# A change to a kernel

A Trainium2 kernel in Tile. Each change is traced through the code before it is run; then its result is given, and at the end why.

## The inputs

From the reference program:

~~~python
D_MODEL = 2048
BATCH = 1
SEQ = 512
DEPTH = 1
MEM_LEN = 256
EPS = 1e-6
NEG = -1e30
BIG = 1e30
NSA_HEADS = 8
NSA_KV_HEADS = 2
NSA_GROUP = NSA_HEADS // NSA_KV_HEADS
NSA_DK = 128
NSA_DV = 128
CMP_LEN = 32
CMP_STRIDE = 16
CMP_HIDDEN = 256
SEL_BLOCK = 64
SEL_TOP = 16
WINDOW = 512
NSA_QBLOCK = 64
GLA_HEADS = 4
GLA_DK = 128
GLA_DV = 256
GLA_GATE_RANK = 16
GLA_GATE_NORM = 16.0
GLA_CHUNK = 64
D_MIX = NSA_HEADS * NSA_DV + GLA_HEADS * GLA_DV
MEM_HEADS = 4
MEM_DH = 128
D_FF = -(-8 * D_MODEL // (3 * 256)) * 256
IN_SIZES = (
    NSA_HEADS * NSA_DK,
    NSA_KV_HEADS * NSA_DK, NSA_KV_HEADS * NSA_DV,
    NSA_KV_HEADS * NSA_DK, NSA_KV_HEADS * NSA_DV,
    NSA_KV_HEADS * NSA_DK, NSA_KV_HEADS * NSA_DV,
    3 * NSA_HEADS,
    GLA_HEADS * GLA_DK, GLA_HEADS * GLA_DK,
    GLA_HEADS * GLA_DV,
    GLA_GATE_RANK,
    GLA_HEADS * GLA_DV,
)
D_IN = sum(IN_SIZES)
kernel_name = 'hymba_nsa_gla_alibi_memory_block'
~~~

The reference program's inputs, by name, type and shape:

~~~text
x: float32 [1, 512, 2048]
mem: float32 [1, 256, 2048]
g_mix: float32 [1, 2048]
w_in: float32 [1, 2048, 5672]
b_nsa_gate: float32 [1, 24]
g_q: float32 [1, 128]
g_kc: float32 [1, 128]
g_ks: float32 [1, 128]
g_kw: float32 [1, 128]
pe_k: float32 [1, 32, 128]
pe_v: float32 [1, 32, 128]
w_ck1: float32 [1, 4096, 256]
w_ck2: float32 [1, 256, 128]
w_cv1: float32 [1, 4096, 256]
w_cv2: float32 [1, 256, 128]
g_nsa_out: float32 [1, 128]
w_gk2: float32 [1, 16, 512]
b_gk: float32 [1, 512]
g_gla_out: float32 [1, 256]
w_out: float32 [1, 2048, 2048]
g_cross: float32 [1, 2048]
g_mem: float32 [1, 2048]
w_cq: float32 [1, 2048, 512]
w_ck: float32 [1, 2048, 512]
w_cv: float32 [1, 2048, 512]
g_cq: float32 [1, 128]
g_ck: float32 [1, 128]
w_co: float32 [1, 512, 2048]
g_ffn: float32 [1, 2048]
w_gu: float32 [1, 2048, 11264]
w_down: float32 [1, 5632, 2048]
~~~

## The kernel

This version passes the check below. Parts that the changes do not touch are left out, as marked.

~~~python
import math
from contextlib import ExitStack
import numpy as np
import concourse.bass as bass
import concourse.tile as tile
from concourse import mybir
from concourse._compat import with_exitstack
F32 = mybir.dt.float32
F32R = mybir.dt.float32r
U32 = mybir.dt.uint32
AF = mybir.ActivationFunctionType
OP = mybir.AluOpType
AX = mybir.AxisListType
T = 512
D = 2048
KT = D // 128
MEM = 256
NT = T // 128
D_FF = 5632
NF = D_FF // 128
KP = KT // 2
NB = D_FF // 512
AHEAD = 150
EVICT = 170
NK = NF // 2
NH = 8
GH = 4
GATE_NORM = 16.0
EPS = 1e-6
HEAD_SCALE = 128.0 ** -0.5
LEVELS = (64, 32, 16, 8, 4, 2, 1)
UM = {s: 128 + 128 * n for n, s in enumerate(LEVELS)}
POFF = (0, 128, 384, 768)
PTB = 1
MIX_ORDER = (0, 1, 4, 5, 2, 3, 8, 9, 10, 11, 12, 6, 13, 14, 15, 7)
IN_ORDER = (1, 2, 8, 3, 9, 4, 10, 5, 11, 6, 12, 7, 13)
TOFF = (0, 512, 896, 1152)
W_SUM, W_NORM, W_LEVEL = 3, 2, 2
LAG = 3
SUMS = ((80, 190, 16), (222, 268, 4), (298, 311, 2), (323, 388, 10))
LATE_SUMS = 12
SV = {}
# ... lines 43 to 48 left out
NSV = _n
@with_exitstack
def hybrid_block(ctx: ExitStack, tc: tile.TileContext, x_t, mem_t, sv, cmat, umask, w_a, w_r67, w_v, w_vg, w_v3,
                 w_vsw, w_gk2, w_c1, w_c2, w_out, w_cq, w_ck, w_cv, w_co, w_gu, w_down, y_t):
    nc = tc.nc
    V, S, G, PE = nc.vector, nc.scalar, nc.gpsimd, nc.tensor
    const = ctx.enter_context(tc.tile_pool(name="const", bufs=1))
    held = ExitStack()
    pool_b = held.enter_context(tc.tile_pool(name="sbb", bufs=1))
    first = ExitStack()
    pool = first.enter_context(tc.tile_pool(name="sba", bufs=1, side="right"))
    LATE = {"X", "P", "PH", "PL", "Q", "n", "e", "st", "ss", "sm", "mn", "cf"}
    dram = ctx.enter_context(tc.tile_pool(name="dram", bufs=8, space=bass.MemoryType.DRAM))
    psp = ctx.enter_context(tc.tile_pool(name="ps", bufs=1, space=bass.MemoryType.PSUM))
    def sb(shape, tag, bufs, dt=F32):
        return (pool_b if tag in LATE else pool).tile(shape, dt, name=tag, tag=tag, bufs=bufs)
    def small(tag, bufs):
        return sb([128, 32], tag, bufs)
    def triple(tag):
        return small(tag, 2)[:, :3 * NT].rearrange("p (a i) -> p a i", i=NT)
    for tag, n, bufs in (("wh", 1024, 3), ("wl", 1024, 3), ("w", 1024, 2)):
        sb([128, n], tag, bufs, F32 if tag == "w" else F32R)
    def bank(tag):
        return psp.tile([128, 512], F32, name=tag, tag=tag, bufs={"mm": 3, "s": 2, "t": 2, "o": 1}[tag])
    BUFS = {"X": 32, "KV": 12, "M": 4, "Q": 4, "st": 4, "e": 2, "q1": 2, "n": 3, "on": 3, "rs": 1, "ss": 1}
    def row(tag, dt=F32):
        return sb([128, 512], tag, BUFS[tag], dt)
    last_mm = [None]
    def mm(*args, **kw):
        last_mm[0] = PE.matmul(*args, **kw)
    class Flows:
        def __init__(self):
            self.now, self.live, self.marks = 0, [], []
        def start(self, gen):
            f = [0, gen]
            self.live.append(f)
            self.step(f)
        def step(self, f):
            try:
                f[0] = self.now + next(f[1])
            except StopIteration:
                self.live.remove(f)
        def tick(self):
            self.now += 1
            while self.marks and self.marks[0][0] <= self.now:
                self.marks.pop(0)[1]()
            for f in list(self.live):
                if f[0] <= self.now:
                    self.step(f)
        def until(self, ready):
            while not ready():
                self.tick()
        def drain(self):
            self.until(lambda: not self.live)
    flows = Flows()
    td = [dram.tile([128, 2048], F32, name="td", tag="td", bufs=NK) for kp in range(NK)]
    def add_quarters(j, accumulate):
        dst = [td[i % NK][:, 1024 * (i // NK):1024 * (i // NK) + 1024] for i in (j, j - NK)]
        def go():
            if accumulate:
                i = G.dma_start(dst[0], dst[1] if j >= NK else w_down[1, j], accum_op=OP.add, max_dma_last_dim=2048)
            else:
                i = G.dma_start(dst[0], w_down[0 if j >= NK else 3, j % NK])
            tc.add_manual_dep(i.ins, last_mm[0].ins.name,
                              mybir.DependencyInfo(mybir.DependencyClass.Sync, mybir.DependencyReason.DATA),
                              reason="in its turn")
        return go
# ... lines 116 to 118 left out
    def split(hi, lo, src, gain=None):
        if gain is None:
            return S.copy(hi, src), V.tensor_sub(lo, src, hi)
        return (S.activation(hi, src, AF.Copy, scale=gain),
                V.scalar_tensor_tensor(lo, src, gain, hi, op0=OP.mult, op1=OP.subtract))
    last_cast = [None]
    def split_row(src, gain=None, tag="X"):
        pair = row(tag, F32R), row(tag, F32R)
        last_cast[0] = split(*pair, src, gain)[0]
        return pair
    class Weights:
        def __init__(self, src, cols, cut=1024, ahead=400, raws=(), step=1024):
            self.src, self.cols, self.cut, self.step, self.raws, self.parts = src, cols, cut, step, raws, []
            self.done = False
            if ahead:
                with tc.high_priority(offset=ahead):
                    while len(self.parts) * cut < cols:
                        self.load()
# ... lines 137 to 149 left out
        def __call__(self, a, n):
            if a // self.cut == len(self.parts):
                self.load()
            hi, lo = self.parts[a // self.cut]
            c = a % self.cut
            return hi[:, c:c + n], lo[:, c:c + n]
    def mm3(ps, lhs, rhs, start, stop, again=False):
        mm(ps, lhs[0], rhs[0], start=start, stop=False, skip_group_check=again)
        mm(ps, lhs[0], rhs[1], start=False, stop=False, skip_group_check=again)
        mm(ps, lhs[1], rhs[0], start=False, stop=stop, skip_group_check=again)
    def part(pair, a, n):
        return pair[0][:, a:a + n], pair[1][:, a:a + n]
    held_vecs = const.tile([128, 192], F32, name="vecs")
    vecs = held_vecs[:, :NSV]
    ident = const.tile([128, 128], F32, name="ident")
    cm = pool.tile([128, 640], F32, name="cm")
    nc.sync.dma_start(vecs, sv)
    S.preload_act_table_set("natural_log_exp_and_others")
    ones_r = pool.tile([128, 128], F32R, name="ones_r")
    dist, cdist = cm[:, 0:512], cm[:, 512:640]
    def vec(name, i=0, p=slice(0, 128)):
        a = SV[name][0] + i
        return vecs[p, a:a + 1]
    eps, one = vec("eps"), vec("one")
    ones = pool.tile([128, 64], F32, name="ones")
# ... lines 175 to 185 left out
    def inv_rms(dst, src, n, tmp):
        S.activation(dst, src, AF.Ln, bias=eps, scale=1.0 / n)
        S.activation(dst, dst, AF.Exp, scale=-0.5)
        S.activation(tmp, dst, AF.Square)
        V.scalar_tensor_tensor(tmp, src, n * EPS, tmp, op0=OP.add, op1=OP.mult)
        V.tensor_scalar(tmp, tmp, -0.5 / n, 1.5, op0=OP.mult, op1=OP.add)
        V.tensor_mul(dst, dst, tmp)
    def column_sums(sq, cols=T, tag="n", ps="s", wait=1, ahead=0):
        hi, lo = row(tag, F32R)[:, :cols], row(tag, F32R)[:, :cols]
        with tc.high_priority(offset=ahead):
            split(hi, lo, sq)
        yield wait
        ps = bank(ps)[:, :cols]
        mm(ps, ones_r, hi, start=True, stop=False)
        mm(ps, ones_r, lo, start=False, stop=True)
        return ps
    def token_norm(ss, n, cols=T):
        rs = row("rs")[:, :cols]
        ps = yield from column_sums(ss, cols, ahead=200)
        inv_rms(rs, ps, n, row("n")[:, :cols])
        return rs
    def token_norm_col(ss, n, tiles, more=None):
        ps = bank("s")
        for i in range(tiles):
            mm(ps[:, i:i + 1], ss[:, 128 * i:128 * i + 128], one, start=True, stop=more is None)
            if more is not None:
                mm(ps[:, i:i + 1], more[:, 128 * i:128 * i + 128], one, start=False, stop=True)
        rc = const.tile([128, 8], F32, name="rc", tag="rc", bufs=4)[:, :tiles]
        inv_rms(rc, ps[:, :tiles], n, const.tile([128, 32], F32, name="rt", tag="rt", bufs=1)[:, :tiles])
        return rc
    def head_norm(ps, rs, gain, dst, cols=T):
# ... lines 217 to 221 left out
        sq = row("n")[:, :cols]
# ... lines 223 to 231 left out
    def wide(dt=F32):
        return sb([128, 544], "KS", 4, dt)
    def project(w, src, cols=T, m=128):
        ps = bank("mm")
        for kt in range(len(src)):
            mm3(ps[:m, :cols], w(m * kt, m), src[kt], start=kt == 0, stop=kt == len(src) - 1)
            if kt % (2 * T // cols) == 1:
                flows.tick()
        return ps[:m, :cols]
    def natural(src, lhs, cols, n, before=None, after=None, tags=("mm", "mm", "o", "mm"), fine=False):
        acc = [bank(tags[i]) for i in range(n)]
        for kq in range(4):
# ... lines 244 to 258 left out
    def natural_end(acc, a, b, r, dst):
        out = []
        for i, t in enumerate(acc):
            d = dst(i)
            out.append(d)
            if isinstance(d, tuple):
                split(*d, t[:, a:b], r[:, i:i + 1])
            else:
                S.activation(d, t[:, a:b], AF.Copy, scale=r[:, i:i + 1])
        return out
    def spill(t):
        d = dram.tile([128, 512], F32, name="spill")
        G.dma_start(d, t)
        return d
    xg = []
    ss = row("ss")
    first_x = []
    def load_x(kt):
        xr = row("st")
        with tc.high_priority(offset=0 if kt < 4 else 40 if kt < 8 else 100):
# ... lines 279 to 286 left out
        sq = row("n")
        with tc.high_priority(offset=200 if kt == KT - 1 else -20 if kt < 4 else 0):
            S.activation(sq, xr, AF.Square)
            V.tensor_add(ss, ss, sq)
    def x_ahead(kq):
        while kq and len(xg) < min(4 * kq + 4, KT):
            load_x(len(xg))
        if kq == 3:
            flows.start(x_norm())
    def x_lhs(kt, i):
        if kt == len(xg):
            load_x(kt)
        return part(xg[kt], 128 * i, 128)
    norm = {}
    def x_norm():
        norm["row"] = yield from token_norm(ss, D)
        norm["col"] = token_norm_col(ss, D, NT)
# ... lines 304 to 309 left out
    rc2 = small("rc2", 1)[:, :NT]
# ... lines 311 to 317 left out
    gates = pool.tile([128, NT, 24], F32, name="gates")
    def in_tile(n):
        return project(Weights(w_a[n], 2048), xg)
# ... lines 321 to 332 left out
        S.activation(gates, gates, AF.Exp, scale=-1.0)
        V.tensor_scalar(gates, gates, 1.0, None, op0=OP.add)
# ... lines 335 to 351 left out
    fold = pool.tile([128, 64], F32, name="fold")
# ... lines 353 to 355 left out
    def steps(t, *dims):
        return type(t)(t.tensor, t.offset, [t.ap[0], *dims])
    def block(j):
        a = 128 * (j // 2) if j % 2 else 256 + 128 * (j // 2)
        return slice(a, a + 128)
# ... lines 361 to 366 left out
        S.activation(t1, pz, AF.Abs, bias=b)
        S.activation(t1, t1, AF.Exp, scale=-1.0)
        S.activation(t1, t1, AF.Ln, bias=one)
        la = row("q1")
        V.tensor_scalar(la, pz, b, 0.0, op0=OP.add, op1=OP.min)
# ... lines 372 to 382 left out
        at = sb([128, 1280], "P", 2)
        G.memset(at[:, :512], 0.0)
        diag = at[:, :512].rearrange("p (j i) -> p j i", i=128)
        def place(s, ps):
            if s == 0:
                m = um[0][:, 0:128][:, None, :].to_broadcast([128, NT, 128])
                V.copy_predicated(diag, m, ps.rearrange("p (j i) -> p j i", i=128))
                return
            c = UM[s]
            k = 64 // s
            m = um[c // 512][:, c % 512:c % 512 + 128].rearrange("p (u n s) -> p u n s", u=2, s=s)
            V.copy_predicated(steps(at, (256 + s, 2), (128, 2), (2 * s, k), (1, s)),
                              m[:, :, None].to_broadcast([128, 2, 2, k, s]),
                              steps(ps, (s, 2), (128, 2), (2 * s, k), (1, s)))
        yield 1
        ps = bank("s")
# ... lines 399 to 402 left out
        def level(s, ex):
            def v(t):
                return t.rearrange("p (n t s) -> p n t s", t=2, s=s)
            V.tensor_mul(v(ex)[:, :, 0], v(k)[:, :, 0], v(ex)[:, :, 0])
            if s == 256:
                for a, b in ((256, 384), (384, 256)):
                    V.tensor_mul(ex[:, a:a + 128], q[:, b:b + 128], ex[:, a:a + 128])
            else:
                V.tensor_mul(v(ex)[:, :, 1], v(q)[:, :, 0 if s == 128 else 1], v(ex)[:, :, 1])
            return ex
# ... lines 413 to 461 left out
        before = None
# ... lines 463 to 489 left out
        sq, s1 = row("on"), row("on")
# ... lines 491 to 504 left out
        ps = in_tile(2 * h)
# ... lines 506 to 527 left out
    def compress_unit(acc, which, lu, halves):
        w = Weights(w_c1[which, lu], 2048)
        for l in range(8):
            c = 128 * (l % 4)
            hi, lo = w(256 * l, 256)
            both = (acc[:, :256], halves[l // 4][:, c:c + 128], hi)
            high = (acc[:64, :256], halves[l // 4][:, c:c + 64], lo)
            first, last = lu == 0 and l == 0, lu == 3 and l == 7
            for i, m in enumerate((both, high) if first else (high, both)):
                mm(*m, start=first and i == 0, stop=last and i == 1)
            if l % 4 == 3:
                flows.tick()
# ... lines 540 to 546 left out
        S.activation(h1, pre, AF.Exp, scale=-1.0)
        V.tensor_scalar(h1, h1, 1.0, None, op0=OP.add)
# ... lines 549 to 558 left out
    def short_rows(n):
        us = []
        for kv in range(2):
            ps = in_tile(n + kv)
            u = row("KV")
            V.tensor_mul(u, ps, rs)
            us.append(u)
        return us
# ... lines 567 to 569 left out
    vc = pool.tile([96, 256], F32R, name="vc")
    done = set()
    def finish(gen, name):
        yield from gen
        done.add(name)
# ... lines 575 to 612 left out
    def nsa_head(h, ps):
# ... lines 614 to 617 left out
        sq = row("n")
# ... lines 619 to 629 left out
        V.tensor_scalar(sl, sl, slope, None, op0=OP.mult)
# ... lines 631 to 637 left out
        def coefficients(b):
            V.reciprocal(cf[:, b, :], sm[:, b, :])
            V.tensor_mul(cf[:, b, :], cf[:, b, :], gates[:, :, 3 * h + b])
        pc, pc3 = sb([128, NT, 32], "pc", 1), sb([128, NT, 3, 32], "pc3", 1)
        def visible(i, s):
            V.scalar_tensor_tensor(pc[:, i], cdist[:, 32 * i:32 * i + 32], sl[:, i:i + 1], s, op0=OP.mult, op1=OP.add)
        def weigh_blocks():
            V.tensor_reduce(mn[:, 0, :], pc, axis=AX.X, op=OP.min)
            V.tensor_sub(pc, mn[:, 0, :][:, :, None].to_broadcast([128, NT, 32]), pc)
            V.tensor_mul(pc, pc, sc[:, :, None].to_broadcast([128, NT, 32]))
            S.activation(pc, pc, AF.Exp)
            V.reduce_sum(sm[:, 0, :], pc, axis=AX.X)
            coefficients(0)
            V.tensor_mul(pc3, pc[:, :, None, :].to_broadcast([128, NT, 3, 32]),
                         cf[:, 0, :][:, :, None, None].to_broadcast([128, NT, 3, 32]))
        ps_ = []
        def scale(b):
            coefficients(1 + b)
            for i in range(NT):
                n = 128 * (i + 1)
                pi = ps_[b][:, POFF[i]:POFF[i] + n]
                V.tensor_scalar(pi, pi, cf[:, 1 + b, i:i + 1], None, op0=OP.mult)
# ... lines 660 to 694 left out
        for b in range(2):
            pt = sb([128, 1280], "PH", PTB, F32R), sb([128, 1280], "PL", PTB, F32R)
            def turn(j):
                n = 128 * (NT - j)
                tp = bank("t")
                for i in range(j, NT):
                    PE.transpose(tp[:, 128 * (i - j):128 * (i - j) + 128],
                                 ps_[b][:, POFF[i] + 128 * j:POFF[i] + 128 * j + 128], ident)
                split(*part(pt, TOFF[j], n), tp[:, :n])
            def weigh(j):
                n = 128 * (NT - j)
                mm3(o[:, 128 * j:], part(vsw[j], 256 * b + 128 * kv, 128), part(pt, TOFF[j], n),
                    start=False, stop=b == 1 and j == NT - 1)
# ... lines 708 to 720 left out
        sq = row("on")
# ... lines 722 to 735 left out
    def swish_gate(m, ps):
        t = row("st")
        G.dma_start(t, mix[8 + m])
        r1, e = row("q1"), row("st")
        V.tensor_mul(r1, ps, rs)
        S.activation(e, r1, AF.Exp, scale=-1.0)
        S.activation(e, e, AF.Ln, bias=one)
        S.activation(e, e, AF.Exp, scale=-1.0)
        V.tensor_mul(r1, r1, e)
        V.tensor_mul(t, t, r1)
        mix[8 + m] = spill(t) if m < 6 else t
    for n in IN_ORDER:
        ps = in_tile(16 + n)
# ... lines 749 to 753 left out
    ps = [bank("mm") for _ in range(2)]
# ... lines 755 to 772 left out
    ss = row("ss")
    x1g, x1d = [], []
    mem = {"k": [], "v": []}
    def load_mem(kt, hi, lo, raw, squares):
        t = row(raw)
        (nc.sync if squares else G).dma_start(t, mem_t[:, MEM * kt:MEM * kt + 512])
# ... lines 779 to 785 left out
        sq = row("n" if kt else "rs")
        S.activation(sq, t, AF.Square)
        if kt:
            V.tensor_add(mem["ss"], mem["ss"], sq)
# ... lines 790 to 808 left out
    def mem_norm():
        s = mem["ss"][:, :MEM]
        V.tensor_add(s, s, mem["ss"][:, MEM:])
        yield 1
        mem["col"] = token_norm_col(s, D, 2)
# ... lines 814 to 817 left out
        ss, f, tmp = [small(t, 2)[:, :8] for t in ("sm", "mn", "cf")]
# ... lines 819 to 843 left out
    def project_keys():
        flows.start(mem_norm())
        acc_k = [bank("t"), bank("t")]
        for kq in range(4):
            w = Weights(w_ck[kq], 2048)
            for k in range(4):
                kt = 4 * kq + k
                for i in range(2):
                    mm3(acc_k[i], part(mem["k"][kt], 128 * i, 128), w(512 * k, 512), start=kt == 0, stop=kt == KT - 1)
                flows.tick()
        flows.start(mem_keys(acc_k))
# ... lines 855 to 862 left out
    for m in range(KT):
        ps = begun[m] if m < 2 else project(Weights(w_out[m], 2048), mixp)
        added = V.tensor_add(xs[m], ps, xs[m])
        if m % 2 == 0:
            x1d.append(dram.tile([128, 1024], F32, name="x1", tag="x1", bufs=KP))
# ... lines 868 to 881 left out
    def cross_norm(ss):
        yield 1
        r = token_norm_col(ss, D, NT)
        r2 = const.tile([128, 8], F32, name="rc", tag="rc", bufs=4)[:, :4]
        V.tensor_mul(r2, r, r)
        rc.extend((r, r2))
    flows.start(cross_norm(ss))
    oc = []
    def cross_head(h, ps, wait):
# ... lines 891 to 894 left out
        sq = row("n")
        S.activation(sq, ps, AF.Square)
        yield 3
        pn = bank("s")
        for i in range(NT):
            mm(pn[:, i:i + 1], sq[:, 128 * i:128 * i + 128], one, start=True, stop=True)
        cf = triple("cf")
        sc, tmp, v = cf[:, 0], cf[:, 1], cf[:, 2]
# ... lines 903 to 907 left out
        for a in range(2):
            yield 1
            s = bank("s")
            for i in range(2):
                mm3(s[:, MEM * i:MEM * i + MEM], part(q, 128 * (2 * a + i), 128), part(ckp, MEM * h, MEM),
                    start=True, stop=True)
            p = row("e")
            two = slice(2 * a, 2 * a + 2)
            V.tensor_reduce(mn[:, 0, two], s.rearrange("p (i n) -> p i n", i=2), axis=AX.X, op=OP.max, negate=True)
            V.tensor_mul(mn[:, 0, two], mn[:, 0, two], sc[:, two])
            for i in range(2):
                j = 2 * a + i
                S.activation(p[:, MEM * i:MEM * i + MEM], s[:, MEM * i:MEM * i + MEM], AF.Exp,
                             bias=mn[:, 0, j:j + 1], scale=sc[:, j:j + 1], accum_out=sm[:, 0, j:j + 1])
            V.reciprocal(mn[:, 1, two], sm[:, 0, two])
            for i in range(2):
                j = 2 * a + i
                pi = p[:, MEM * i:MEM * i + MEM]
                V.tensor_scalar(pi, pi, mn[:, 1, j:j + 1], None, op0=OP.mult)
            halves.append(p)
        yield 3
# ... lines 929 to 942 left out
    sb([128, 24], "pad", 1)
    first.close()
    pool1 = ctx.enter_context(tc.tile_pool(name="sb1", bufs=1, side="right", reuse_waits="tile"))
    BUFS2 = {"T2": 8, "raw": 3, "qh": 5, "ql": 4, "PA": 16, "PB": 16, "C": 8, "hT": 1}
    COLS2 = {"raw": 2048, "qh": 1024, "ql": 1024, "PB": 1280}
    def sb1(tag, dt=F32):
        return pool1.tile([128, COLS2.get(tag, 512)], dt, name=tag, tag=tag, bufs=BUFS2[tag])
    for tag in ("T2", "raw", "qh", "ql"):
        sb1(tag)
    pool1.tile([128, 24], F32, name="pad")
    done_split = [None]
    def split_cols(raw, a, n):
        hi, lo = sb1("qh", F32R), sb1("ql", F32R)
        done_split[0] = split(hi[:, :n], lo[:, :n], raw[:, a:a + n])
        return hi, lo
    def wide_weights(src, ahead, queue):
        with tc.high_priority(offset=ahead):
            raw = sb1("raw")
            w = []
            for a in (0, 1024):
                queue.dma_start(raw[:, a:a + 1024], src[:, a:a + 1024])
                w.append(split_cols(raw, a, 1024))
        return lambda a, n: part(w[a // 1024], a % 1024, n)
    def behind(splits, h, wait=0):
        with tc.issue_after(splits[0].ins), tc.issue_after(splits[1].ins):
            flows.start(cross_head(h, qs[h], wait))
    def mem_again(n):
        with tc.high_priority(offset=150):
            load_mem(2 * n, row("X", F32R), row("X", F32R), "st", False)
    ws = [wide_weights(w_cq[h], 400, G) for h in (2, 3)]
    behind(done_split[0], 0)
    behind(done_split[0], 1, 4)
    qs.append(project(ws[0], x1g))
    wv = []
    def value_weights(j):
        with tc.high_priority(offset=150):
            if j % 2 == 0:
                wv.append(sb1("raw"))
            raw, a = wv[j // 2], 1024 * (j % 2)
            nc.sync.dma_start(raw[:, a:a + 1024], w_cv[j // 2, :, a:a + 1024])
            return split_cols(raw, a, 1024)
    halves = [value_weights(0)]
    behind(done_split[0], 2, 3)
    qs.append(project(ws[1], x1g))
    mem_again(0)
    with tc.issue_after(mem["split"][0].ins), tc.issue_after(mem["split"][1].ins):
        halves.append(value_weights(1))
    behind(mem["split"], 3)
    acc_v = [bank("mm"), bank("mm")]
    for j in range(8):
# ... lines 993 to 996 left out
        order = [(k, i) for k in range(2) for i in range(2)]
        for k, i in order if j < 7 else sorted(order, key=lambda o: o[1]):
            kt = 2 * j + k
            mm3(acc_v[i], part(mem["v"][kt], 128 * i, 128), part(halves[j], 512 * k, 512),
                start=kt == 0, stop=kt == KT - 1)
        flows.tick()
        flows.tick()
    cv = natural_end(acc_v, 0, 512, mem["col"], lambda i: row("st"))
    def co_part(ps, w, m, hs):
        for h in hs:
            mm3(ps, part(w, 256 * h + 128 * (m % 2), 128), oc[h], start=h == 0, stop=h == 3)
    both_raw = {}
    def raw_pair(p):
        both_raw[p] = raw = sb1("raw")
        if p < KP:
            nc.sync.dma_start(raw[:, :1024], w_co[p])
        if 0 <= p - LAG < KP:
            nc.sync.dma_start(raw[:, 1024:1536], w_gu[0, p - LAG, :, 1536:2048])
            nc.sync.dma_start(raw[:, 1536:2048], w_gu[0, p - LAG, :, 0:512])
    def co_weights(p, ahead=60):
        with tc.high_priority(offset=ahead):
            raw_pair(p)
            return split_cols(both_raw[p], 0, 1024)
# ... lines 1020 to 1033 left out
    pool2 = ctx.enter_context(tc.tile_pool(name="sb2", bufs=1, reuse_waits="tile"))
    def sb2(tag, dt=F32):
        return pool2.tile([128, COLS2.get(tag, 512)], dt, name=tag, tag=tag, bufs=BUFS2[tag])
    for tag in ("C", "hT", "PA", "PB"):
        sb2(tag)
    x1 = []
    for g in x1d:
        if len(x1) < 8:
            for c in (0, 512):
                t = sb2("PA")
                G.dma_start(t, g[:, c:c + 512])
                x1.append(t)
        else:
            t = sb2("PB")
            G.dma_start(t[:, :1024], g)
            x1 += [t[:, c:c + 512] for c in (0, 512)]
    for m in range(4):
        co_part(ps4[m], ws[m // 2], m, (3,))
    ss, ssd = sb2("hT"), dram.tile([128, 512], F32, name="ss", tag="ss", bufs=1)
    combos, x2d = [], []
    def begin_combos(m, x):
        if m % 2 == 0:
            if m < KT - 2:
                t = sb2("PB")
                both = t[:, 0:512], t[:, 512:1024], t
            else:
                both = sb2("C"), sb2("C")
            combos.append(both)
        both = combos[-1]
        S.activation(both[m % 2], x, AF.Copy, scale=vec("g_ffn", m))
        if m % 2:
            first = sb2("PA", F32R), sb2("PA", F32R)
            combos[-1] = [first, None, both]
            if m < KT - 1:
                q = both[2][:, :1024].rearrange("p (a c) -> p a c", a=2)[:, :, :256]
                split(*[t.rearrange("p (a c) -> p a c", a=2) for t in first], q)
            else:
                for i in range(2):
                    split(*part(first, 256 * i, 256), both[i][:, :256])
    def form_sums(kp):
        both = combos[kp][2]
        a, b = [[t[:, 256 * i:256 * i + 256] for i in range(2)] for t in both[:2]]
        s1 = both[2][:, 1024:] if kp < KP - 1 else sb2("C")[:, :256]
        V.tensor_add(s1, a[1], b[1])
        V.tensor_sub(a[1], a[0], a[1])
        V.tensor_sub(a[0], s1, a[0])
        V.tensor_sub(b[0], b[0], a[0])
        rest = sb2("PB", F32R), sb2("PB", F32R)
        combos[kp][1] = rest
        if kp < KP - 1:
            split(*rest, both[2])
        else:
            split(*part(rest, 0, 512), both[0])
            split(*part(rest, 512, 512), both[1])
            split(*part(rest, 1024, 256), s1)
    def factor(kp, a, i):
        return part(combos[kp][a > 1], 256 * (0, 1, 3, 4, 0, 1, 2)[a] + 128 * i, 128)
    def add_tile(m):
        xr = x1[m]
        if m < 4:
            ps = ps4[m]
        else:
            ps = bank("mm")
            co_part(ps, ws[m // 2], m, range(4))
        V.tensor_add(xr, ps, xr)
        if m % 4 == 0:
            x2d.append(dram.tile([128, 2048], F32, name="x2", tag="x2", bufs=4))
        S.dma_start(x2d[-1][:, 512 * (m % 4):512 * (m % 4) + 512], xr)
        begin_combos(m, xr)
        sq = ss if m == 0 else sb2("C")
        S.activation(sq, xr, AF.Square)
        if m == 1:
            G.dma_start(ssd, sq)
        elif m:
            G.dma_start(ssd if m % 2 else ss, sq, accum_op=OP.add)
    kept = [None] * KP
    def weights_1(n, kp):
        raw = sb1("raw")
        nc.sync.dma_start(raw[:, :1536], w_gu[n, kp, :, 512:2048])
        V.tensor_sub(raw[:, 0:1024], raw[:, 0:1024], raw[:, 512:1536])
        a = split_cols(raw, 0, 1024)
        V.tensor_add(raw[:, 1536:2048], raw[:, 0:512], raw[:, 1024:1536])
        kept[kp] = sb1("T2")
        S.copy(kept[kp], raw[:, 1536:2048])
        b = split_cols(raw, 1024, 1024)
        return part(b, 512, 512), part(b, 0, 512), part(a, 0, 512), part(a, 512, 512)
    def weights_2(n, kp):
        raw = sb1("raw")
        nc.sync.dma_start(raw[:, :1024], w_gu[n, kp, :, 0:1024])
        V.tensor_sub(raw[:, 1024:1536], raw[:, 0:512], kept[kp])
        a = split_cols(raw, 0, 1024)
        b = split_cols(raw, 1024, 512)
        return part(a, 0, 512), part(b, 0, 512), part(a, 512, 512)
    def weights_a(kp):
        p = kp + LAG
        with tc.high_priority(offset=60):
            if p >= KP:
                if p not in both_raw:
                    both_raw[p] = raw = sb1("raw")
                    for i in range(2):
                        if kp + i < KP:
                            nc.sync.dma_start(raw[:, 1024 * i:1024 * i + 512], w_gu[0, kp + i, :, 1536:2048])
                            nc.sync.dma_start(raw[:, 1024 * i + 512:1024 * i + 1024], w_gu[0, kp + i, :, 0:512])
                            both_raw[p + i] = raw
                a = split_cols(both_raw[p], 1024 * ((p - KP) % 2), 1024)
            else:
                a = split_cols(both_raw[p], 1024, 1024)
        return part(a, 0, 512), part(a, 512, 512)
    splits_b = {}
    def weights_b(n, kp):
        raw = sb1("raw")
        nc.sync.dma_start(raw[:, :1536], w_gu[n, kp, :, 512:2048])
        V.tensor_sub(raw[:, 0:1024], raw[:, 0:1024], raw[:, 512:1536])
        a = split_cols(raw, 0, 1024)
        V.tensor_add(raw[:, 1536:2048], raw[:, 0:512], raw[:, 1024:1536])
        kept[kp] = sb1("T2")
        S.copy(kept[kp], raw[:, 1536:2048])
        b = split_cols(raw, 1536, 512)
        splits_b[kp] = done_split[0]
        return part(b, 0, 512), part(a, 0, 512), part(a, 512, 512)
    def weights_c(n, kp):
        raw = sb1("raw")
        nc.sync.dma_start(raw[:, :1024], w_gu[n, kp, :, 0:1024])
        V.tensor_sub(raw[:, 0:512], raw[:, 0:512], kept[kp])
        a = split_cols(raw, 0, 1024)
        return part(a, 0, 512), part(a, 512, 512)
    def product(banks, kp, a, w, start, stop, again):
        for i in range(2):
            mm3(banks[i], factor(kp, a, i), w, start=start, stop=stop, again=again)
    PHASE_1 = (4, 0, 5, 3)
    PHASE_2 = (1, 2, 6)
    def phase(load, banks, plan, middle, last, fresh, ahead, extra, fence=()):
        ws = {}
        def weights(kp):
            with tc.high_priority(offset=AHEAD if kp > 1 else ahead), ExitStack() as behind:
                if kp == 2:
                    for i in fence:
                        behind.enter_context(tc.issue_after(i.ins))
                ws[kp] = load(kp)
        for kp in range(2):
            weights(kp)
        for p, a in enumerate(plan):
            for kp in range(2):
                product(banks[p], kp, a, ws[kp][p], fresh and kp == 0, False, not fresh)
        for kp in range(2, KP):
            weights(kp)
            for p in last if kp == KP - 1 else middle:
                product(banks[p], kp, plan[p], ws[kp][p], False, kp == KP - 1, not fresh)
            for go in extra.get(kp, ()):
                go()
    GRP = [range(g, min(g + 2, NB)) for g in range(0, NB, 2)]
    hd = [dram.tile([128, 7 * 512 * len(g)], F32, name="h", tag=f"h{g[0]}", bufs=1) for g in GRP]
    def turn(hs, n, k, tag="s"):
        def go():
            ps = [bank(tag), bank(tag)]
            for f in range(2):
                c = 256 * k + 128 * f
                for i in range(NT):
                    PE.transpose(ps[f][:, 128 * i:128 * i + 128], hs[i][:, c:c + 128], ident)
            e, o, a, b = [sb1("T2") for _ in range(4)]
            S.copy(e, ps[0])
            S.copy(o, ps[1])
            x, y = slice(0, 256), slice(256, 512)
            V.tensor_sub(a[:, x], e[:, y], o[:, y])
            V.tensor_sub(b[:, x], e[:, x], e[:, y])
            V.tensor_sub(a[:, y], a[:, x], e[:, x])
            V.tensor_add(b[:, y], o[:, x], a[:, y])
            d = hd[n // 2].rearrange("q (p c) -> q p c", p=7)
            c = 512 * (n % 2) + 256 * k
            S.dma_start(d[:, 0, c:c + 256], e[:, x])
            for p, t in ((1, o), (3, a), (5, b)):
                S.dma_start(d[:, p:p + 2, c:c + 256], t.rearrange("q (p c) -> q p c", p=2))
        return go
    first_banks = [bank("t"), bank("t")], [bank("s"), bank("s")]
    def first_products(kp, w):
        for i, banks in enumerate(first_banks):
            product(banks, kp, i, w[i], kp == 0, kp == KP - 1, False)
    for p in range(KP):
        if 1 <= p < KP - 1:
            ws.append(co_weights(p + 1))
        if p >= LAG:
            w = weights_a(p - LAG)
        for m in (2 * p, 2 * p + 1):
            add_tile(m)
        if p >= LAG:
            first_products(p - LAG, w)
        if 0 < p < KP - 1:
            form_sums(p - 1)
    for kp in range(KP - LAG, KP):
        first_products(kp, weights_a(kp))
    tw = {(step, kp): dram.tile([128, 1024], F32, name="tw", tag="tw", bufs=8) for kp in range(4) for step in (1, 3)}
    def make_sum(step, kp, accumulate):
        def go():
            src = ((w_down[0, kp], w_down[1, kp]) if step == 1 else (w_down[2, kp], td[kp][:, 1024:]))[accumulate]
            if accumulate:
                i = G.dma_start(tw[step, kp], src, accum_op=OP.add, max_dma_last_dim=2048)
            else:
                i = G.dma_start(tw[step, kp], src)
            tc.add_manual_dep(i.ins, last_mm[0].ins.name,
                              mybir.DependencyInfo(mybir.DependencyClass.Sync, mybir.DependencyReason.DATA),
                              reason="in its turn")
        return go
    assert len(sums) == 2 * LATE_SUMS
    ready_made = sums + [make_sum(*k, accumulate) for k in tw for accumulate in range(2)]
    def two_sums():
        return {kp: [ready_made.pop(0)] for kp in (3, 7) if ready_made}
    rc2 = []
    gate = []
    hs = None
    fence = ()
    for n in range(NB):
        if n == 0:
            b1, bp = first_banks
            u, c11 = [sb2("C") for _ in range(2)], [sb2("C") for _ in range(2)]
            with tc.high_priority(offset=2 * EVICT):
                for i in range(2):
                    fa = S.copy(u[i], b1[i])
                for i in range(2):
                    fv = V.tensor_add(c11[i], u[i], bp[i])
            bu, b2, b3 = [bank("mm"), bank("mm")], [bank("mm"), bank("o")], [bank("t"), bank("t")]
            def last_sums():
                with tc.high_priority(offset=AHEAD):
                    for kp in (KP - 2, KP - 1):
                        with tc.issue_after(splits_b[kp - KP + 3][0].ins), tc.issue_after(splits_b[kp - KP + 3][1].ins):
                            form_sums(kp)
            phase(lambda kp: weights_b(n, kp), (bu, b2, b3), (4, 5, 3), (1, 2, 0), (0, 1, 2), True, 40,
                  {2: [last_sums]}, (fa, fv))
        else:
            b1 = c11 = [bank("mm"), bank("mm")]
            bu = [bank("s"), bank("s")]
            b2 = [bank("t"), bank("t")]
            b3 = [bank("mm"), bank("o")]
            phase(lambda kp: weights_1(n, kp), (bu, b1, b2, b3), PHASE_1, (2, 3, 1, 0), (1, 0, 2, 3), True, AHEAD, two_sums(),
                  fence)
            u = [sb2("C") for _ in range(2)]
        c22 = [sb2("C") for _ in range(2)]
        with tc.high_priority(offset=EVICT):
            for i in range(2):
                if n:
                    fa = S.copy(u[i], b1[i])
                V.tensor_add(u[i], u[i], bu[i])
            for i in range(2):
                V.tensor_add(c22[i], u[i], b2[i])
            for i in range(2):
                fv = V.tensor_add(c22[i], c22[i], b3[i])
        extra = {}
        if hs:
            extra = {2: [turn(hs, n - 1, 0)], 4: [turn(hs, n - 1, 1)], 6: [lambda: gate.append(last_mm[0])]}
            extra.update(two_sums())
        if n == 0:
            def scales():
                ss2 = sb2("C")
                G.dma_start(ss2, ssd)
                rc2.append(token_norm_col(ss, D, NT, ss2))
            phase(lambda kp: weights_c(n, kp), (b2, b3), (2, 6), (0, 1), (0, 1), False, AHEAD, {3: [scales]}, (fv,))
            rc2 = rc2[0]
        else:
            phase(lambda kp: weights_2(n, kp), (b1, b2, b3), PHASE_2, (1, 0, 2), (0, 1, 2), False, AHEAD, extra,
                  (fa, fv))
        g1, g2 = [sb2("C") for _ in range(2)], [sb2("C") for _ in range(2)]
        with tc.high_priority(offset=EVICT):
            for i in range(2):
                fa = S.activation(g1[i], c11[i], AF.Silu, scale=rc2[:, i:i + 1])
            for i in range(2):
                V.tensor_add(g2[i], u[i], b2[i])
            for i in range(2):
                fv = V.tensor_add(u[i], u[i], b3[i])
        fence = fa, fv
        for i in range(2):
            S.activation(g2[i], g2[i], AF.Silu, scale=rc2[:, 2 + i:3 + i])
        for i in range(2):
            V.scalar_tensor_tensor(g1[i], u[i], rc2[:, i:i + 1], g1[i], op0=OP.mult, op1=OP.mult)
        for i in range(2):
            V.scalar_tensor_tensor(g2[i], c22[i], rc2[:, 2 + i:3 + i], g2[i], op0=OP.mult, op1=OP.mult)
        hs = g1 + g2
    STEPS = ((6,), (0, 3), (4, 5), (1, 2))
    quad = [(i, j) for i in range(2) for j in range(2)]
    groups, dw = {}, {}
    SPLIT_AT = {(1, 3): (1, 6)}
    for s in (1, 2, 3):
        SPLIT_AT[s, 4], SPLIT_AT[s, 5] = (s, 10), (s, 14)
        if s > 1:
            SPLIT_AT[s, 0], SPLIT_AT[s, 1], SPLIT_AT[s, 2], SPLIT_AT[s, 3] = (s - 1, 18), (s, 2), (s, 4), (s, 6)
    h_raw = {}
    def split_h(step, g):
        n = 512 * len(GRP[g])
        for a in STEPS[step]:
            hi, lo = sb2("PB", F32R), sb2("PB", F32R)
            split(hi[:, :n], lo[:, :n], h_raw.pop((a, g))[:, :n])
            groups[a, g] = hi, lo
    def load_h(step, g):
        n = 512 * len(GRP[g])
        for a in STEPS[step]:
            raw = h_raw[a, g] = sb2("PB")
            i = G.dma_start(raw[:, :n], hd[g][:, a * n:a * n + n])
            if step == 0 and g in (2, 3):
                tc.add_manual_dep(i.ins, gate[-1].ins.name,
                                  mybir.DependencyInfo(mybir.DependencyClass.Sync, mybir.DependencyReason.DATA),
                                  reason="in its turn")
        if (step, g) not in SPLIT_AT:
            split_h(step, g)
    def late_splits(step, kp):
        for (s, g), at in SPLIT_AT.items():
            if at == (step, kp):
                with tc.issue_after(done_split[0][0].ins), tc.issue_after(done_split[0][1].ins):
                    split_h(s, g)
    def load_w(step, kp):
        with tc.high_priority(offset=AHEAD):
            raw = sb1("raw")
            x, y = raw[:, :1024], raw[:, 1024:]
            if step == 0:
                nc.sync.dma_start(x, w_down[3, kp])
                nc.sync.dma_start(y, w_down[3, kp + 1])
            elif step == 1:
                nc.sync.dma_start(x, w_down[0, kp])
                nc.sync.dma_start(y, tw.get((1, kp), w_down[1, kp]))
            elif step == 2:
                nc.sync.dma_start(raw, td[kp])
                x, y = y, x
# ... lines 1353 to 1365 left out
    def down_product(step, r, kp, which):
        a, c = STEPS[step][r], 256 * (kp % 4)
        fresh = (step, r) != (2, 0)
        for x in which:
            i, j = quad[x]
            mm3(banks[r][x], part(groups[a, kp // 4], c + 128 * i, 128), part(dw[step, kp][r], 512 * j, 512),
                start=fresh and kp == 0, stop=kp == NK - 1, again=not fresh)
    res = {}
    def turn_x2(m, raw):
        b, j = m // 8, m % 8 // 4
        if m % 8 == 0:
            res[1, b] = [sb1("T2") for _ in range(4)]
            if b:
                res[0, b] = [sb2("C") for _ in range(4)]
            else:
                res[0, b] = [sb2("PA") for _ in range(4)]
        ps = bank("t")
        for i in range(NT):
# ... lines 1384 to 1387 left out
    def store(x, a, b):
        i, j = quad[x]
        c = 1024 * b + 512 * j
        nc.sync.dma_start(y_t[2 * a + i, :, c:c + 512], res[a, b][x])
    def gather(op, a, b, src, x, last=False, halves=False):
        if halves:
            i, j = quad[x]
            for c, queue in ((0, nc.sync), (256, nc.scalar)):
                op(res[a, b][x][:, c:c + 256], res[a, b][x][:, c:c + 256], src[x][:, c:c + 256])
                n = 1024 * b + 512 * j + c
                queue.dma_start(y_t[2 * a + i, :, n:n + 256], res[a, b][x][:, c:c + 256])
            return
        op(res[a, b][x], res[a, b][x], src[x])
        if last:
            store(x, a, b)
    def gather_all(*steps):
        for s in steps:
            for x in range(4):
                gather(*s[:4], x, *s[4:])
    ADD, SUB = V.tensor_add, V.tensor_sub
    SETS = ("mm", "o", "t", "t"), ("s", "s", "mm", "mm")
# ... lines 1409 to 1411 left out
    for step, plan in enumerate(STEPS):
        rs_ = range(len(plan))
        if step == 0:
            banks[0] = banks[1]
        elif step == 1:
            banks = [[bank(t) for t in SETS[r]] for r in rs_]
        elif step == 2:
            banks[1] = [bank(t) for t in SETS[1]]
        else:
            banks = [[bank(t) for t in SETS[r]] for r in rs_]
        for kp in range(NK):
# ... lines 1423 to 1425 left out
            if kp in (1, NK - 1):
                for r in rs_ if kp == 1 or step == 2 else reversed(rs_):
                    for x in range(4):
                        for k in (kp - 1, kp):
                            down_product(step, r, k, (x,))
                        if step == 3 and kp == NK - 1:
                            gather(ADD, *((0, 0), (1, 0))[r], banks[r], x, True, (r, x) == (0, 3))
            elif 1 < kp < NK - 2:
                for r in rs_:
                    down_product(step, r, kp, range(4))
            if step == 0 and kp % 2 and 5 <= kp < 21:
                for m in (kp - 5, kp - 4):
                    if m % 4 == 0:
                        raw = sb1("raw")
                        nc.sync.dma_start(raw, x2d[m // 4])
                    turn_x2(m, raw)
            if step == 0 and kp in (2, 4):
                turn(hs, NB - 1, kp // 2 - 1, "t")()
            if step == 0 and kp in (5, 11):
                load_h(0, len(GRP) - (2 if kp == 5 else 1))
            if step < 3 and kp % 4 == 3:
                load_h(step + 1, kp // 4)
        if step < 3:
            load_h(step + 1, len(GRP) - 1)
        with tc.high_priority(offset=EVICT):
            if step == 0:
                gather_all((ADD, 0, 1, banks[0]))
            elif step == 1:
                gather_all((ADD, 0, 1, banks[1]), (ADD, 1, 1, banks[1]), (ADD, 0, 0, banks[0]))
            elif step == 2:
                u = [sb2("C") for x in range(4)]
                for x in range(4):
                    S.copy(u[x], banks[0][x])
# ... lines 1459 to 1461 left out
        if step == 2:
            for x in range(4):
                store(x, 0, 1)
            gather_all((SUB, 1, 1, u, True), (ADD, 1, 0, u))
_OUT = (4, 128, 2048)
def _a_tiles(w):
    k, n = w.shape
    return np.ascontiguousarray(w.reshape(k // 128, 128, n // 128, 128).transpose(2, 1, 0, 3)).reshape(
        n // 128, 128, k)
def _b_group(w):
    return np.ascontiguousarray(w.reshape(4, 4, 128, w.shape[1]).transpose(0, 2, 1, 3)).reshape(4, 128, -1)
# ... lines 1473 to 1501 left out
    tiles = []
# ... lines 1503 to 1512 left out
    def col(v):
        return v.reshape(-1, 128).T
    sv = np.zeros((128, NSV), f)
    def put(name, v):
        s = SV[name]
        sv[:, s[0]:s[1]] = v
# ... lines 1519 to 1528 left out
    def c1(w):
        return np.ascontiguousarray(w.reshape(4, 8, 128, 256).transpose(0, 2, 1, 3)).reshape(4, 128, 2048)
    def c2(w):
        return w.reshape(2, 128, 128).transpose(1, 0, 2)
# ... lines 1533 to 1552 left out
def kernel(**inputs):
    import concourse.bacc as bacc
    from concourse.bass_utils import run_bass_kernel_spmd
    arrays = _pack(inputs)
    nc = bacc.Bacc("TRN2", target_bir_lowering=False, num_devices=1)
    args = [nc.dram_tensor(k, v.shape, mybir.dt.from_np(v.dtype), kind="ExternalInput").ap()
            for k, v in arrays.items()]
    args.append(nc.dram_tensor("out_0_dram", _OUT, F32, kind="ExternalOutput").ap())
    with tile.TileContext(nc) as tc:
        hybrid_block(tc, *args)
    r = run_bass_kernel_spmd(nc, [arrays], core_ids=[0])
    return r.results[0]["out_0_dram"].reshape(1, T, D)
~~~

## The check

Each version is built for the chip and then run in the instruction-level simulator with its race detector on. The run must end, and the outputs must be finite and agree with the reference within bounds. A version can fail by a data race, a semaphore race, a deadlock, NaN or inf, wrong values, a read of memory that it has not written, or a refusal by the build. The simulator fills memory that was never written with NaN and refuses most reads of bytes that still belong to an earlier tile. Tile gives a tile its slot at its first write; tiles of one tag take their slots in the order in which the code first writes them, while other ready work may be reordered; a deadlock over slots is found when the kernel is built.

## Change 1, to the kernel above

~~~diff
--- before.py
+++ after.py
@@ -1100,12 +1100,26 @@
             x2d.append(dram.tile([128, 2048], F32, name="x2", tag="x2", bufs=4))
         S.dma_start(x2d[-1][:, 512 * (m % 4):512 * (m % 4) + 512], xr)
         begin_combos(m, xr)
-        sq = ss if m == 0 else sb2("C")
-        S.activation(sq, xr, AF.Square)
-        if m == 1:
-            G.dma_start(ssd, sq)
-        elif m:
-            G.dma_start(ssd if m % 2 else ss, sq, accum_op=OP.add)
+    squares = {}
+    def load_square(m, gate):
+        t = squares[m] = sb2("C") if m else ss
+        i = G.dma_start(t, x2d[m // 4][:, 512 * (m % 4):512 * (m % 4) + 512])
+        tc.add_manual_dep(i.ins, gate.ins.name,
+                          mybir.DependencyInfo(mybir.DependencyClass.Sync, mybir.DependencyReason.DATA),
+                          reason="in its turn")
+    def add_squares(now, then):
+        def go():
+            with tc.issue_after(done_split[0][0].ins):
+                for m in now:
+                    S.activation(squares[m], squares[m], AF.Square)
+            for m in now:
+                if m == 1:
+                    G.dma_start(ssd, squares[m])
+                elif m:
+                    G.dma_start(ssd if m % 2 else ss, squares[m], accum_op=OP.add)
+            for m in then:
+                load_square(m, last_mm[0])
+        return go
     kept = [None] * KP
     def weights_1(n, kp):
         raw = sb1("raw")
@@ -1221,6 +1235,13 @@
             form_sums(p - 1)
     for kp in range(KP - LAG, KP):
         first_products(kp, weights_a(kp))
+        if kp == KP - 3:
+            for m in range(5):
+                load_square(m, last_mm[0])
+        elif kp == KP - 2:
+            add_squares((0, 1, 2), ())()
+        else:
+            add_squares((3, 4), ())()
     tw = {(step, kp): dram.tile([128, 1024], F32, name="tw", tag="tw", bufs=8) for kp in range(4) for step in (1, 3)}
     def make_sum(step, kp, accumulate):
         def go():
@@ -1251,19 +1272,26 @@
                 for i in range(2):
                     fv = V.tensor_add(c11[i], u[i], bp[i])
             bu, b2, b3 = [bank("mm"), bank("mm")], [bank("mm"), bank("o")], [bank("t"), bank("t")]
+            with tc.issue_after(fv.ins):
+                for m in range(5, 9):
+                    load_square(m, last_mm[0])
             def last_sums():
                 with tc.high_priority(offset=AHEAD):
                     for kp in (KP - 2, KP - 1):
                         with tc.issue_after(splits_b[kp - KP + 3][0].ins), tc.issue_after(splits_b[kp - KP + 3][1].ins):
                             form_sums(kp)
             phase(lambda kp: weights_b(n, kp), (bu, b2, b3), (4, 5, 3), (1, 2, 0), (0, 1, 2), True, 40,
-                  {2: [last_sums]}, (fa, fv))
+                  {2: [last_sums, add_squares((5, 6), (9, 10))], 3: [add_squares((7, 8), (11, 12))],
+                   4: [add_squares((9, 10), (13, 14))], 5: [add_squares((11, 12), (15,))], 6: [add_squares((13, 14), ())],
+                   7: [add_squares((15,), ())]}, (fa, fv))
+            G.dma_start(ss, ssd, accum_op=OP.add)
         else:
             b1 = c11 = [bank("mm"), bank("mm")]
             bu = [bank("s"), bank("s")]
             b2 = [bank("t"), bank("t")]
             b3 = [bank("mm"), bank("o")]
-            phase(lambda kp: weights_1(n, kp), (bu, b1, b2, b3), PHASE_1, (2, 3, 1, 0), (1, 0, 2, 3), True, AHEAD, two_sums(),
+            extra = two_sums()
+            phase(lambda kp: weights_1(n, kp), (bu, b1, b2, b3), PHASE_1, (2, 3, 1, 0), (1, 0, 2, 3), True, AHEAD, extra,
                   fence)
             u = [sb2("C") for _ in range(2)]
         c22 = [sb2("C") for _ in range(2)]
@@ -1282,29 +1310,34 @@
             extra.update(two_sums())
         if n == 0:
             def scales():
-                ss2 = sb2("C")
-                G.dma_start(ss2, ssd)
-                rc2.append(token_norm_col(ss, D, NT, ss2))
-            phase(lambda kp: weights_c(n, kp), (b2, b3), (2, 6), (0, 1), (0, 1), False, AHEAD, {3: [scales]}, (fv,))
-            rc2 = rc2[0]
+                with tc.issue_after(last_mm[0].ins):
+                    rc2.append(token_norm_col(ss, D, NT))
+            phase(lambda kp: weights_c(n, kp), (b2, b3), (2, 6), (0, 1), (0, 1), False, AHEAD,
+                  {7: [scales]}, (fv,))
         else:
             phase(lambda kp: weights_2(n, kp), (b1, b2, b3), PHASE_2, (1, 0, 2), (0, 1, 2), False, AHEAD, extra,
                   (fa, fv))
-        g1, g2 = [sb2("C") for _ in range(2)], [sb2("C") for _ in range(2)]
+        g1 = [sb2("C") for _ in range(2)] if n else c11
+        g2 = [sb2("C") for _ in range(2)]
         with tc.high_priority(offset=EVICT):
-            for i in range(2):
-                fa = S.activation(g1[i], c11[i], AF.Silu, scale=rc2[:, i:i + 1])
+            if n:
+                for i in range(2):
+                    fa = S.activation(g1[i], c11[i], AF.Silu, scale=rc2[0][:, i:i + 1])
             for i in range(2):
                 V.tensor_add(g2[i], u[i], b2[i])
             for i in range(2):
                 fv = V.tensor_add(u[i], u[i], b3[i])
-        fence = fa, fv
+        fence = (fa, fv) if n else (fv,)
+        r = rc2[0]
+        if n == 0:
+            for i in range(2):
+                S.activation(g1[i], g1[i], AF.Silu, scale=r[:, i:i + 1])
         for i in range(2):
-            S.activation(g2[i], g2[i], AF.Silu, scale=rc2[:, 2 + i:3 + i])
+            S.activation(g2[i], g2[i], AF.Silu, scale=r[:, 2 + i:3 + i])
         for i in range(2):
-            V.scalar_tensor_tensor(g1[i], u[i], rc2[:, i:i + 1], g1[i], op0=OP.mult, op1=OP.mult)
+            V.scalar_tensor_tensor(g1[i], u[i], r[:, i:i + 1], g1[i], op0=OP.mult, op1=OP.mult)
         for i in range(2):
-            V.scalar_tensor_tensor(g2[i], c22[i], rc2[:, 2 + i:3 + i], g2[i], op0=OP.mult, op1=OP.mult)
+            V.scalar_tensor_tensor(g2[i], c22[i], r[:, 2 + i:3 + i], g2[i], op0=OP.mult, op1=OP.mult)
         hs = g1 + g2
     STEPS = ((6,), (0, 3), (4, 5), (1, 2))
     quad = [(i, j) for i in range(2) for j in range(2)]
~~~

### Trace

1. The hunks in order.
   - `add_tile` loses its Square and its accumulation into `ss`/`ssd`, and with them one tag-"C" tile per m > 0.
   - New `load_square` reloads x2 from DRAM into `ss` or a "C" tile on G, gated by a matmul. New `add_squares` squares in place on ACT and accumulates by G DMA.
   - The loop over the last three kp loads m = 0..4, then adds 0..2, then 3, 4.
   - For n == 0, loads 5..8 follow `c11`; adds and loads 5..15 hang on phase-1 trips 2..7; then `G.dma_start(ss, ssd, accum_op=OP.add)`. For n > 0, `two_sums()` moves into `extra`.
   - `scales` loses `ss2`, runs at kp 7 and uses one "s" bank.
   - `rc2` stays a list, `g1` is `c11` for n == 0, and the fence is `(fv,)`.

2. Coverage of m. Adds: (0,1,2), (3,4), then (5,6) at kp 2, (7,8) at 3, (9,10) at 4, (11,12) at 5, (13,14) at 6, (15) at 7. Loads: 0..4, 5..8, then 9,10 at kp 2, 11,12 at 3, 13,14 at 4, 15 at 5. `phase` runs `extra.get(kp, ())` for kp 2..7, so all six keys fire. Each m is loaded once before its add and added once.

3. Are the loaded bytes the right ones? `S.dma_start(x2d[-1][:, 512 * (m % 4):...], xr)` writes piece m of tile m // 4, and the load reads the same piece. All 16 `add_tile` calls precede `load_square(0)` in code. `x2d` has 4 tiles, and nothing of them is recycled. Both sides are tracked DRAM tiles, so the read waits for the write's completion. `xr` is not changed between its store and the old Square, so the values agree.

4. The sums. `ss` gets x2[0], then Square in place, then even m accumulate. `ssd` is set by m = 1 in the first add and then takes odd m. The last DMA adds `ssd` into `ss` after m = 15 in code. The Trainium skill warns that an accumulate beside another access of the same bytes loses writes unless the earlier semaphore is awaited; here every access is to one tracked tile (`ss` or `ssd`), so each later DMA waits. It is on G with equal F32 dtypes, which is where the skill allows accumulating DMA. `ss` is the only written "hT" tile, so its single slot is enough.

5. Do the "C" slots (8) deadlock? First-write order: combos 14, 15 (two tiles), squares 1..4, u0, u1, c11 0, 1, squares 5, 6, 7, 8, s1 of `form_sums(7)`, squares 9..15, c22 ×2, g2 ×2.
   - Combos 2 + squares 4 + u 2 fill the 8 slots. c11 takes those of squares 1, 2, freed by ACT Squares ordered behind the `weights_a(6)` cast and by G DMAs. Neither needs u or c11.
   - Squares 5, 6 take the slots of 3, 4. Held: combos 2, u 2, c11 2, squares 2. Squares 7, 8 wait for 5, 6 to be added at kp 2.
   - s1 comes next and must wait for 7 or 8 to be added at kp 3, since the combos themselves are only released after `form_sums(7)`.

6. Does that last wait close a cycle? Add (7,8) needs its loads, gated by the last matmul of `first_products(7)`, and an ACT edge to the cast of `weights_b(0, 3)`. That split needs raw, `qh`, `ql` and T2 slots. With `qh` 5 and `ql` 4, each trip uses two of each, so trip 3 needs the products of trip 1 finished. Those use factors 4, 5, 3 of kp 0 and 1, from `form_sums(0)` and `(1)`, long done. No member of this chain needs rest[7]. Only the kp 7 products need it.
   One hazard remains: `form_sums(7)` is high priority, and DVE must also run the `tensor_sub` and `tensor_add` of `weights_b(0, 3)`. Its edge is only to the split of `weights_b(0, 2)`. If s1's add were placed on DVE before those, it would block them. Tile gives the slot at the first write from the free pool, and the release of square 7 depends on that DVE work, so the add cannot be placed before the release is in the order; other ready work goes ahead. No cycle stands in the dependences.

7. Later C tiles. Square 9 follows s1; by then 8 is freed by the same add at kp 3, and `form_sums(7)` frees both combos and s1. With u and c11 holding 4, four slots cycle through 9..15: four can be in flight, and each release rests on the split of kp 4..7 and a G DMA. c22 waits for 13, 14, 15; phase 1's matmuls do not wait on c22, so weights 6 and 7 arrive. At g2 the total is u 2 + c11 2 + c22 2 + g2 2 = 8, an exact fit, with all squares released. For n = 1, u and c22 replace the old u and c22, released by the `scalar_tensor_tensor` lines, while hs holds 4; g1 then waits for `turn(hs, ...)`, which frees 4.

8. PB for rest[7]: rest 0..5 hold 12, both[2] of kp 6 holds 1, rest[6] 2, which makes 15. The sixteenth goes to one half of rest[7], and the other takes both[2]'s slot after its split. `x1` tiles are freed no later than before, as a reader was removed.

9. `issue_after(fv.ins)` around the loads 5..8: the edge applies to fv's engine, Vector, and these DMAs are on G, so nothing is added. In `add_squares` the Squares are on ACT, the engine of `done_split[0][0]`. `split` in `form_sums` does not set `done_split`, so the edge points at the weight split of that trip.

10. `scales` at kp 7 of phase 2: `token_norm_col(ss, D, NT)` has `more=None`, so each column has `start=True, stop=True`. The skill says `first_mm` clears bits, not data, so four finished columns in one bank survive. `ss` there is the outer tile, its last writer the `ssd` accumulate traced earlier. The "s" bank: first_banks[1] is read by the c11 adds and freed; n = 1's bu takes two later and the second waits for `inv_rms`, which depends on none of them. `rc` and `rt` request counts do not change.

11. The consumers. `rc2.append` runs inside phase 2, before `r = rc2[0]`; every printed use is `rc2[0]` or `r`. For n == 0, `g1 = c11` takes Silu in place on SBUF tiles, then the product u·r·g1 in place; c11 has no other reader, since u was formed from its own copy of b1. `r` is rebound later only by loops. `fence` as `(fv,)` suits `for i in fence`. For n > 0, `extra = two_sums()` pops in the same order, and `extra = {}` follows before the second use.

12. No space is added: the tags and buffer counts stay. The riskiest new access is s1 of `form_sums(7)` queued behind squares 7 and 8 in tag "C"; it closes because `3: [add_squares((7, 8), (11, 12))]` depends on its loads and on the weights of trip 3, and neither needs rest[7]. The second is the accumulate of `ssd` into `ss`, closed by tracked tile dependences. The bodies of `load_w` and `turn_x2` are partly left out, but the changed names are not seen to reach them. The forecast is a pass, with a build deadlock over "C" as the remaining risk.

Verdict before the run: it passes the check (chance of passing: 84 in 100).

### Result

The version passed the check.

## Why change 1 passed

A near version deadlocked:

~~~text
DeadlockException: Deadlock detected!
Tile s_9991 (needed by I-9992, InstMatmult from kernel.py::78) is waiting for a slot of tag 's' (without tag= or offset=, a tile's tag is its name) of pool 'ps' (bufs=2); all of that tag's slots are held by s_9871, s_9872.
Tile C_10204 (needed by I-10208, InstTensorCopy from kernel.py::1303) is waiting for a slot of tag 'C' (without tag= or offset=, a tile's tag is its name) of pool 'sb2' (bufs=8); all of that tag's slots are held by C_9367, C_9368, C_9369, C_9370, C_9703, C_9704, C_9863, C_9864.
[cut]
~~~

From that version to this one:

~~~diff
--- before.py
+++ after.py
@@ -1292,6 +1292,4 @@
             b3 = [bank("mm"), bank("o")]
             extra = two_sums()
-            if n == 1:
-                extra[2] = [scales]
             phase(lambda kp: weights_1(n, kp), (bu, b1, b2, b3), PHASE_1, (2, 3, 1, 0), (1, 0, 2, 3), True, AHEAD, extra,
                   fence)
@@ -1312,6 +1310,9 @@
             extra.update(two_sums())
         if n == 0:
+            def scales():
+                with tc.issue_after(last_mm[0].ins):
+                    rc2.append(token_norm_col(ss, D, NT))
             phase(lambda kp: weights_c(n, kp), (b2, b3), (2, 6), (0, 1), (0, 1), False, AHEAD,
-                  {}, (fv,))
+                  {7: [scales]}, (fv,))
         else:
             phase(lambda kp: weights_2(n, kp), (b1, b2, b3), PHASE_2, (1, 0, 2), (0, 1, 2), False, AHEAD, extra,
@@ -1328,22 +1329,14 @@
                 fv = V.tensor_add(u[i], u[i], b3[i])
         fence = (fa, fv) if n else (fv,)
-        def gates(u=u, c22=c22, g1=g1, g2=g2, first=n == 0):
-            r = rc2[0]
-            if first:
-                for i in range(2):
-                    S.activation(g1[i], g1[i], AF.Silu, scale=r[:, i:i + 1])
+        r = rc2[0]
+        if n == 0:
             for i in range(2):
-                S.activation(g2[i], g2[i], AF.Silu, scale=r[:, 2 + i:3 + i])
-            for i in range(2):
-                V.scalar_tensor_tensor(g1[i], u[i], r[:, i:i + 1], g1[i], op0=OP.mult, op1=OP.mult)
-            for i in range(2):
-                V.scalar_tensor_tensor(g2[i], c22[i], r[:, 2 + i:3 + i], g2[i], op0=OP.mult, op1=OP.mult)
-        if n:
-            gates()
-        else:
-            def scales(gates=gates):
-                with tc.issue_after(last_mm[0].ins):
-                    rc2.append(token_norm_col(ss, D, NT))
-                gates()
+                S.activation(g1[i], g1[i], AF.Silu, scale=r[:, i:i + 1])
+        for i in range(2):
+            S.activation(g2[i], g2[i], AF.Silu, scale=r[:, 2 + i:3 + i])
+        for i in range(2):
+            V.scalar_tensor_tensor(g1[i], u[i], r[:, i:i + 1], g1[i], op0=OP.mult, op1=OP.mult)
+        for i in range(2):
+            V.scalar_tensor_tensor(g2[i], c22[i], r[:, 2 + i:3 + i], g2[i], op0=OP.mult, op1=OP.mult)
         hs = g1 + g2
     STEPS = ((6,), (0, 3), (4, 5), (1, 2))
~~~

The easiest place to break is the norm that scales the gates of n = 0. `token_norm_col` needs a bank of tag "s" (2 buffers), and the last reads of n = 0's `u` and `c22`, four "C" slots, wait for its result.

This version runs it in phase 2 of n = 0, through `{7: [scales]}`. The banks of `first_banks[1]` were already read by the `c11` adds, and `bu = [bank("s"), bank("s")]` of n = 1 comes later. The Silu and `scalar_tensor_tensor` lines stand directly after phase 2, so the old `u` and `c22` are released before n = 1 asks for `u`.

The near version used `extra[2] = [scales]` in phase 1 of n = 1. There `s_9991` waited on `s_9871` and `s_9872`, the two `bu` banks of n = 1, the only "s" tiles asked for between `g2` of n = 0 and the norm. Those are released by `V.tensor_add(u[i], u[i], bu[i])`, after `S.copy(u[i], b1[i])`, line 1303 by the hunk headers, the copy that waited for `C_10204`. All eight "C" slots were held, by count two each of n = 0's `u`, `c11`, `c22` and `g2`. The last reads of `u` and `c22` stood in `gates()`, behind the norm that lacked the bank; `c11` and `g2` go on as `hs` to the still later `turn(hs, ...)`.

The rule, from the code and the message: a tile waits for a slot of its tag. The near version never built.

On a chip. No chip run of this version is shown, and a pass in the simulator leaves that open.

The trace in hindsight. The forecast was right. Step 10 decided it: the norm's "s" bank precedes `bu` of n = 1. Step 7 adds that `u` and `c22` are "released by the `scalar_tensor_tensor` lines".

False in step 7: "c22 waits for 13, 14, 15". Four slots cycle through squares 9 to 15, so 12 to 15 are the last four holders. The two `c22` tiles need only two of these freed, 12 and one of 13 or 14; `g2` takes the other two.

Step 6 leaned on an assumption about how the builder places s1's add; the pass settles that doubt for this build. Step 12 ranked s1 riskiest, while the near version broke at the norm's bank.

To carry over. When a norm or scale step is moved across iterations, list the PSUM tag it needs and the tiles its result releases. Then check that the earlier holders of that tag do not themselves wait for those tiles.
